# A change to a kernel

A Trainium2 kernel in Tile for eight cores. Each change is traced through the code before it is run; then its result is given, and at the end why.

## The inputs

From the reference program:

~~~python
D_MODEL = 1024
BATCH = 1
SEQ = 256
DEPTH = 2
CHUNK = 64
D_MIX = D_MODEL
D_MLSTM = D_MIX // 2
N_MLSTM_HEADS = 4
DH_MLSTM = D_MLSTM // N_MLSTM_HEADS
D_LRU = D_MIX - D_MLSTM
N_LRU_BLOCKS = 8
DB_LRU = D_LRU // N_LRU_BLOCKS
CONV_WIDTH = 4
LRU_C = 8.0
D_FF = 2816
N_EXPERTS = 8
TOP_K = 2
N_DENSE = (DEPTH + 1) // 2
N_MOE = DEPTH // 2
EPS = 1e-6
SPLITS = (D_MLSTM, 2 * D_MLSTM, 3 * D_MLSTM, 4 * D_MLSTM,
          4 * D_MLSTM + N_MLSTM_HEADS, 4 * D_MLSTM + 2 * N_MLSTM_HEADS,
          4 * D_MLSTM + 2 * N_MLSTM_HEADS + D_LRU)
D_IN = 4 * D_MLSTM + 2 * N_MLSTM_HEADS + 2 * D_LRU
kernel_name = 'hybrid_mlstm_rglru_moe_trunk'
~~~

The reference program's inputs, by name, type and shape, before any split over the cores:

~~~text
x: bfloat16 [1, 256, 1024]
c: bfloat16 [1, 1024]
w_ada: bfloat16 [2, 1024, 6144]
b_ada: bfloat16 [2, 6144]
g_norm_mix: bfloat16 [2, 1024]
g_norm_ffn: bfloat16 [2, 1024]
w_in: bfloat16 [2, 1024, 3080]
w_conv_qk: bfloat16 [2, 4, 1024]
b_conv_qk: bfloat16 [2, 1024]
b_gates: bfloat16 [2, 8]
w_conv_lru: bfloat16 [2, 4, 512]
b_conv_lru: bfloat16 [2, 512]
w_lru_a: bfloat16 [2, 8, 64, 64]
b_lru_a: bfloat16 [2, 512]
w_lru_x: bfloat16 [2, 8, 64, 64]
b_lru_x: bfloat16 [2, 512]
lru_lambda: bfloat16 [2, 512]
g_mix_out: bfloat16 [2, 1024]
w_out: bfloat16 [2, 1024, 1024]
w_ff_gate: bfloat16 [1, 1024, 2816]
w_ff_up: bfloat16 [1, 1024, 2816]
w_ff_down: bfloat16 [1, 2816, 1024]
w_router: bfloat16 [1, 1024, 8]
b_router: bfloat16 [1, 8]
w_exp_gate: bfloat16 [1, 8, 1024, 2816]
w_exp_up: bfloat16 [1, 8, 1024, 2816]
w_exp_down: bfloat16 [1, 8, 2816, 1024]
g_final: bfloat16 [1024]
~~~

## The kernel

This version passes the check below. Parts that the changes do not touch are left out, as marked.

~~~python
import math
import concourse.bass as bass
from concourse import mybir
BF = mybir.dt.bfloat16
F32 = mybir.dt.float32
AF = mybir.ActivationFunctionType
OP = mybir.AluOpType
AX = mybir.AxisListType
GROUPS = [list(range(8))]
ALL = ("core_a", "core_b", "hbm")
D = 1024
T = 256
FF = 2816
FFS = 352
EPS = 1e-6
NEG = -1e30
CAP = 96
SET6 = "natural_log_exp_and_others"
SET18 = "silu_and_others"
SETE = "exp_and_others"
SETQ = "sqrt_and_others"
FT = [(0, 128), (128, 128), (256, 96)]
# ... lines 23 to 44 left out
def kernel(tc, ins, outs):
    nc = tc.nc
    out = outs[0][0]
    V, S, P, G, SP = nc.vector, nc.scalar, nc.tensor, nc.gpsimd, nc.sync
# ... lines 49 to 59 left out
    with ExitStack() as es:
        cst = es.enter_context(tc.sbuf_pool(name="cst", bufs=1))
        wk = es.enter_context(tc.sbuf_pool(name="wk", bufs=1))
        big = es.enter_context(tc.sbuf_pool(name="big", bufs=33))
        pp = es.enter_context(tc.psum_pool(name="pp", bufs=8))
        def ps(shape, dt=F32):
            return pp.tile(shape, dt, name="ps", tag="ps")
        ET = mybir.EngineType
        es.enter_context(tc.manual_schedule(engines={ET.PE, ET.Activation, ET.DVE, ET.SP, ET.Pool}))
        def w2(shape, dt, name, bufs=None):
            tag = {"tg": "ri", "tu": "g2", "me": "sge", "fm": "u", "fb": "gl", "ig": "row", "fg": "row", "th": "sge", "fa": "row", "Bc": "row", "cr": "row", "Mr": "row", "mt": "row", "yo": "qx", "hsel": "Wt", "act0": "qk0", "act1": "qk1", "act2": "zp0"}.get(name, name)
            return wk.tile(shape, dt, name=name, tag=tag, bufs=bufs or (4 if tag == "row" else 2 if tag in ("qx", "ri", "sge", "g2", "mact", "selt") else 1))
        ident_src = cst.tile([128, 128], BF, name="onesb")
        onesb = ident_src
        prowA = cst.tile([16, 128], BF, name="prowA")
        prowA2 = cst.tile([10, 128], BF, name="prowA2")
        V.memset(prowA[:], 0.0)
        prow = cst.tile([40, 128], BF, name="prow")
        V.memset(prow[:], 0.0)
        def ld(dst, src, eng=None):
            return (eng or SP).dma_start(out=dst, in_=src)
        def after(d, gate):
            tc.add_manual_dep(d.ins, gate.ins.name, mybir.DependencyInfo(mybir.DependencyClass.Sync, mybir.DependencyReason.DATA), reason="gate")
            return d
        xmsg0 = cst.tile([128, 286], BF, name="xmsg0")
        xin = cst.tile([128, 2, 128], BF, name="xin")
        prowC = cst.tile([8, 128], BF, name="prowC")
# ... lines 87 to 91 left out
        adaA = big.tile([128, 2, 8, 128], BF, name="adaA", tag="s4k")
# ... lines 93 to 98 left out
        def load_ada(lst, l, n, base, i0, i1):
            for i in range(i0, i1):
                t = big.tile([128, 8, 256], BF, name=f"ada{l}_{i}", tag="s4k")
                ld(t[:], ins["w_ada"][l][:, bass.ds(sp_pid * n + (base + 256 * i), 256)].rearrange("(k p) f -> p k f", p=128))
                lst.append(t)
        wins, wouts = [], []
        def alloc_layer_in(l):
            wa = big.tile([128, 8, 256], BF, name=f"wina{l}", tag="s4k")
            wb = big.tile([128, 8, 194], BF, name=f"winb{l}", tag="s4k")
            wk_ = cst.tile([128, 8, 128], BF, name=f"wink{l}")
            wins.append((wa, wb, wk_))
        def load_layer_in(l, part, gate=None):
            src = ins["w_in"][l].rearrange("(k p) f -> p k f", p=128)
            wa, wb, wk_ = wins[l]
            if part == 0:
                g = [ld(wb[:, :, 0:128], src[:, :, bass.ds(sp_h * 128 + 1024, 128)]),
                     ld(wb[:, :, 128:192], src[:, :, bass.ds(sp_pid * 64 + 1536, 64)])]
            else:
                g = [ld(wa[:, :, 0:64], src[:, :, bass.ds(sp_pid * 64 + 2056, 64)]),
                     ld(wa[:, :, 64:128], src[:, :, bass.ds(sp_pid * 64 + 2568, 64)]),
                     ld(wa[:, :, 128:256], src[:, :, bass.ds(sp_h * 128, 128)]),
                     ld(wk_[:], src[:, :, bass.ds(sp_h * 128 + 512, 128)])]
            if gate is not None:
                after(g[0], gate)
        def load_layer_out(l):
            wo = cst.tile([128, 8, 128], BF, name=f"wout{l}")
            ld(wo[0:64], ins["w_out"][l, 0:512, :].rearrange("(r i) f -> i r f", i=64))
            ld(wo[64:128], ins["w_out"][l, 512:1024, :].rearrange("(r i) f -> i r f", i=64))
            wouts.append(wo)
        bgr = cst.tile([1, 16], BF, name="bgr")
# ... lines 129 to 132 left out
        onesf = cst.tile([128, 128], F32, name="onesf")
        V.memset(onesf[:], 1.0)
        identf = cst.tile([128, 128], F32, name="identf")
        G.affine_select(out=identf[:], in_=onesf[:], pattern=[[-1, 128]], compare_op=OP.is_equal, fill=0.0, base=0, channel_multiplier=1)
        identb = cst.tile([128, 128], BF, name="identb")
        G.affine_select(out=identb[:], in_=onesb[:], pattern=[[-1, 128]], compare_op=OP.is_equal, fill=0.0, base=0, channel_multiplier=1)
        cq = ins["w_conv_qk"].rearrange("l j f -> (l j) f")
        wlru = cst.tile([64, 2, 128], BF, name="wlru")
        ghm = cst.tile([1, 2, 64], BF, name="ghm")
        brr = cst.tile([1, 8], BF, name="brr")
        gfr = cst.tile([1, 128], BF, name="gfr")
# ... lines 144 to 154 left out
        def load_gu(dst, nm, gate=None):
            for k0, k1 in ((0, 5), (5, 8)):
                t = big.tile([128, k1 - k0, FFS], BF, name=f"{nm}{k0}", tag="s4k")
                d = ld(t[:], ins[nm][0].rearrange("(k p) f -> p k f", p=128)[:, k0:k1])
                if gate is not None and k0 == 0:
                    after(d, gate)
                dst += [t[:, k - k0, :] for k in range(k0, k1)]
        def load_ffn_rest(gate):
            load_gu(wfu, "w_ff_up", gate)
            for i0, i1 in ((0, 2), (2, 3)):
                t = big.tile([128, i1 - i0, D], BF, name=f"wfd{i0}", tag="s4k")
                for i in range(i0, i1):
                    o, n = FT[i]
                    ld(t[0:n, i - i0, :], ins["w_ff_down"][0, o:o + n, :])
                    wfd.append(t[:, i - i0, :])
        weg, weu, wed = [], [], []
        nexp = [0]
        def load_exp(n, gate=None):
            first = gate is not None
            for _ in range(n):
# ... lines 175 to 179 left out
                if w < 2:
                    wt, nm = ((weg, "w_exp_gate"), (weu, "w_exp_up"))[w]
                    t = big.tile([128, 8, 256], BF, name=f"{nm}{j}", tag="s4k")
                    wt.append(t)
                    d = ld(t[:], ins[nm][0, 0, :, 256 * j:256 * j + 256].rearrange("(k p) f -> p k f", p=128))
                else:
                    t = big.tile([128, 2, D], BF, name=f"wed{j}", tag="s4k")
# ... lines 187 to 191 left out
        upb = cst.tile([128, 128], BF, name="upb")
        G.affine_select(out=upb[:], in_=onesb[:], pattern=[[1, 128]], compare_op=OP.is_gt, fill=0.0, base=0, channel_multiplier=-1)
        maskp = cst.tile([128, 128], BF, name="maskp")
        V.memset(maskp[:], 0.0)
        G.affine_select(out=maskp[:], in_=maskp[:], pattern=[[1, 128]], compare_op=OP.is_ge, fill=-NEG, base=0, channel_multiplier=-1)
        zer = cst.tile([128, 1], F32, name="zer")
        V.memset(zer[:], 0.0)
        upf = cst.tile([128, 128], F32, name="upf")
        G.affine_select(out=upf[:], in_=onesf[:], pattern=[[1, 128]], compare_op=OP.is_ge, fill=0.0, base=0, channel_multiplier=-1)
        iota = cst.tile([128, CAP], BF, name="iota")
        G.iota(iota[:], pattern=[[1, CAP]], base=0, channel_multiplier=0, allow_small_or_imprecise_dtypes=True)
        qtr = cst.tile([128, 1], F32, name="qtr")
        V.memset(qtr[:], 0.25)
        epst = cst.tile([128, 1], F32, name="epst")
        V.memset(epst[:], EPS)
        bgc = cst.tile([1, 2, 194], BF, name="bgc")
        V.memset(bgc[:], 0.0)
        dyn = cst.tile([128, 1], F32, name="dyn")
# ... lines 210 to 212 left out
        condb = cst.tile([128, 8], BF, name="condb")
        S.activation(condb[:], pt[:, 0:8], AF.Silu)
        S.preload_act_table_set(SET6)
        parA = cst.tile([128, 16], F32, name="parA")
        def warm(n):
            pd = ps([128, T])
            for _ in range(n):
                P.matmul(pd[:, 0:T], lhsT=onesb[:], rhs=identf[:].bitcast(BF), start=True, stop=True)
        def allgather(dst, src, pat="R p f -> S p R f"):
            dst, src = (ap if ap.dtype == F32 else ap.bitcast(F32) for ap in (dst, src))
            with tc.collective(replica_groups=GROUPS, shared_outs=[dst], sems=1) as cc:
                n = cc.remote_dma_broadcast_einops(dst, src, remote_sem=cc.sems[0], repeat=pat)
                cc.wait_inc(cc.sems[0], n, acquire=[dst])
        def alltoall(dst, src, pat="R p S f -> S p R f"):
            with tc.collective(replica_groups=GROUPS, shared_outs=[dst], sems=1) as cc:
                n = cc.remote_dma_broadcast_einops(dst, src, remote_sem=cc.sems[0], rearrange=pat)
                cc.wait_inc(cc.sems[0], n, acquire=[dst])
        warm(8)
        own = cst.tile([128, 12], F32, name="own")
        def gemv(cols, pm):
            for i, w in enumerate(cols):
                for k in range(8):
                    P.matmul(pm[:, i:i + 1], lhsT=w[:, k, :], rhs=condb[:, k:k + 1], start=(k == 0), stop=(k == 7))
        mod0 = cst.tile([128, 48], F32, name="mod0")
        mod1 = cst.tile([128, 48], F32, name="mod1")
        def pick(l, c0, c1):
            m = (mod0, mod1)[l]
            V.tensor_copy(own[:, 6 * l + c0:6 * l + c1], m[:, 8 * c0:8 * c1].rearrange("p (c j) -> p c j", j=8)[:, :, bass.ds(v_pid, 1)].rearrange("p c j -> p (c j)"))
        Gs = cst.tile([128, 4], F32, name="Gs")
        def mkG(l, f):
            V.scalar_tensor_tensor(Gs[:, 2 * l + f:2 * l + f + 1], own[:, 6 * l + 3 * f + 1:6 * l + 3 * f + 2], 1.0, parA[:, 12 + 2 * f + l:13 + 2 * f + l], op0=OP.add, op1=OP.mult)
        m2 = cst.tile([128, 6], F32, name="m2")
        xT = cst.tile([128, T], F32, name="xT")
# ... lines 246 to 248 left out
        V.tensor_copy(xT[:], px[:].rearrange("p a t -> p (a t)"))
        sq0 = w2([128, T], BF, "sq")
        S.activation(sq0[:], xT[:], AF.Square)
        pt = ps([128, 32], BF)
        P.transpose(pt[:, 0:16], prowA[0:16, :], identb[0:16, 0:16])
# ... lines 254 to 259 left out
        def send_x(gi):
            w = (286, 274, 262)[gi]
            msg = xmsg0 if gi == 0 else w2([128, w], BF, "xmsg")
            if gi:
                sq = w2([128, T], BF, "sq")
                S.activation(sq[:], xT[:], AF.Square)
            else:
                sq = sq0
            V.tensor_scalar(msg[:, 0:256], xT[:], Gs[:, gi:gi + 1], None, op0=OP.mult)
            pq = ps([128, 2])
            for a in range(2):
                P.matmul(pq[:, a:a + 1], lhsT=sq[:, 128 * a:128 * a + 128], rhs=onesb[:, 0:1], start=True, stop=True)
            c = (0, 3, 6)[gi]
            V.tensor_copy(msg[:, 256:258], own[:, c:c + 1].to_broadcast([128, 2]))
# ... lines 274 to 276 left out
            ev = wk.tile([128, 8, w], BF, name="xev", tag="ev", bufs=2)
# ... lines 278 to 283 left out
        par = cst.tile([128, 40], F32, name="par")
        V.tensor_copy(par[:], pt[:, 0:40])
        sp_t = cst.tile([64, 2], F32, name="sp_t")
        S.activation(sp_t[:], par[0:64, 34:36], AF.Abs)
        S.activation(sp_t[:], sp_t[:], AF.Exp, scale=-1.0)
        S.activation(sp_t[:], sp_t[:], AF.Ln, bias=1.0)
        mxl = cst.tile([64, 2], F32, name="mxl")
        V.tensor_scalar(mxl[:], par[0:64, 34:36], -1.0, 0.0, op0=OP.mult, op1=OP.max)
        cs8 = cst.tile([64, 2], F32, name="cs8")
        V.tensor_tensor(cs8[:], mxl[:], sp_t[:], op=OP.add)
        V.tensor_scalar(cs8[:], cs8[:], -4.0, None, op0=OP.mult)
        nbl = cst.tile([128, 2], F32, name="nbl")
        V.tensor_scalar(nbl[:], par[:, 30:32], 0.5, None, op0=OP.mult)
        hgl = cst.tile([128, 2], F32, name="hgl")
        V.tensor_scalar(hgl[64:128, :], par[64:128, 36:38], 0.5, None, op0=OP.mult)
        wsum = cst.tile([128, 6], F32, name="wsum")
        V.tensor_reduce(wsum[:, 0:4], par[:, 0:16].rearrange("p (g j) -> p g j", j=4), axis=AX.X, op=OP.add)
        V.tensor_reduce(wsum[0:64, 4:6], par[0:64, 20:28].rearrange("p (g j) -> p g j", j=4), axis=AX.X, op=OP.add)
        def diags(l, E):
            dg = cst.tile([128, 2, 4, 128], BF, name="dg")
            dgl = cst.tile([64, 4, 64], BF, name="dgl")
            for j in range(4):
                c = 20 + 4 * l + j
                E.tensor_scalar(dgl[:, j, :], identb[0:64, 0:64], par[0:64, c:c + 1], None, op0=OP.mult)
            for gi in range(2):
                for j in range(4):
                    c = 8 * gi + 4 * l + j
                    E.tensor_scalar(dg[:, gi, j, :], identb[:], par[:, c:c + 1], None, op0=OP.mult)
            return dg, dgl
        ghb = cst.tile([128, 2, 64], F32, name="ghb")
        gfb = cst.tile([128, 128], F32, name="gfb")
        def late_rows():
            pg = ps([128, 128])
            P.matmul(pg[:, 0:128], lhsT=onesb[0:1, :], rhs=ghm[:].rearrange("p l f -> p (l f)"), start=True, stop=True)
            V.tensor_scalar(ghb[:].rearrange("p l f -> p (l f)"), pg[:, 0:128], 0.5, None, op0=OP.mult)
        def late_rows2():
            pg = ps([128, 128])
            P.matmul(pg[:, 0:128], lhsT=onesb[0:1, :], rhs=gfr[:], start=True, stop=True)
            V.tensor_copy(gfb[:], pg[:, 0:128])
        def pick_gates(ev, l):
            wb = wins[l][1]
            V.tensor_copy(wb[:, :, 192:193], ev[:, :, bass.ds(v_h + (262 + 8 * l), 1)])
            V.tensor_copy(wb[:, :, 193:194], ev[:, :, bass.ds(v_h + (266 + 8 * l), 1)])
        def rstd_ln(parts, n, name):
            ss = w2([128, 2], F32, name + "ss")
            g = V.tensor_reduce(ss[:], parts.rearrange("p r a -> p a r"), axis=AX.X, op=OP.add)
            lnv = w2([128, 2], F32, name + "ln")
            S.activation(lnv[:], ss[:], AF.Ln, scale=1.0 / n, bias=epst[:])
            return lnv, g
        def rstd_exp(lnv, name):
            rs = w2([128, 2], F32, name + "rs")
            S.activation(rs[:], lnv[:], AF.Exp, scale=-0.5)
            return rs
        def bcast_rows(col):
            pb = ps([128, T])
            for a in range(2):
                P.matmul(pb[:, 128 * a:128 * a + 128], lhsT=col[:, a:a + 1].to_broadcast([128, 128]), rhs=identf[:], start=True, stop=True)
            return pb
        def vo_shift(l, lhs):
            pr = ps([128, 194])
            for k in range(8):
                P.matmul(pr[:, 0:194], lhsT=lhs(k).to_broadcast([128, 128]), rhs=wins[l][1][:, k, :], start=(k == 0), stop=False)
            P.matmul(pr[:, 0:194], lhsT=onesb[0:1, :], rhs=bgc[:, l, :], start=False, stop=True)
            shv = w2([128, 194], F32, "shv")
            S.activation(shv[:], pr[:, 0:194], AF.Copy)
            return shv
        def mixer(l, ev, dgs, first=False, shv=None):
# ... lines 351 to 358 left out
            NT = T + 1
            pvo = []
            def z_vo(a):
                p = ps([128, 194])
                for k in range(8):
                    P.matmul(p[:, 0:194], lhsT=ev[:, k, 128 * a:128 * a + 128], rhs=wb[:, k, :], start=(k == 0), stop=(k == 7))
                pvo.append(p)
            z_vo(0)
            pb = bcast_rows(lnv)
            rb = w2([128, T], F32, "rb")
            S.activation(rb[:], pb[:, 0:T], AF.Exp, scale=-0.5)
            rs = rstd_exp(lnv, "nrm")
            z_vo(1)
# ... lines 372 to 377 left out
            S.activation(fa[:], gif[:, 1, :], AF.Abs)
            S.activation(fa[:], fa[:], AF.Exp, scale=-1.0)
            S.activation(fa[:], fa[:], AF.Ln, bias=1.0)
            S.preload_act_table_set(SETE)
# ... lines 382 to 392 left out
            V.tensor_scalar(zl[:, 0:3], sc[0:64, 2:3].to_broadcast([64, 3]), -1.0, None, op0=OP.mult)
            gl = w2([128, T], F32, "gl")
            V.tensor_tensor(gl[64:128, :], px[64:128, 0:T], rb[64:128, :], op=OP.mult)
            V.scalar_tensor_tensor(cb[0:64, 2:3], sc[0:64, 2:3], wsum[0:64, 4 + l:5 + l], par[0:64, 28 + l:29 + l], op0=OP.mult, op1=OP.add)
            pz, zps, pcvs, ths, qk = [], [], [], [], []
            def z_qk(gi):
                pq = ps([128, NT])
                for k in range(8):
                    P.matmul(pq[:, 0:NT], lhsT=(wk_[:, k, :] if gi else wa[:, k, 128:256]), rhs=ev[:, k, 0:NT], start=(k == 0), stop=(k == 7))
                pz.append(pq)
            def zp_qk(gi):
                V.tensor_copy(sc[:, gi:gi + 1], pz[gi][:, T:NT])
                zp = w2([128, 3 + T], BF, f"zp{gi}")
                V.tensor_tensor(zp[:, 3:3 + T], pz[gi][:, 0:T], rb[:], op=OP.mult)
                V.tensor_scalar(zp[:, 0:3], sc[:, gi:gi + 1].to_broadcast([128, 3]), -1.0, None, op0=OP.mult)
                V.scalar_tensor_tensor(cb[:, gi:gi + 1], sc[:, gi:gi + 1], wsum[:, 2 * gi + l:2 * gi + l + 1], par[:, 16 + 2 * gi + l:17 + 2 * gi + l], op0=OP.mult, op1=OP.add)
                V.tensor_scalar(cbh[:, gi:gi + 1], cb[:, gi:gi + 1], 0.5, None, op0=OP.mult)
                zps.append(zp)
            def conv_qk(gi):
                pcv = ps([128, T])
                for j in range(4):
                    P.matmul(pcv[:, 0:T], lhsT=dg[:, gi, j, :], rhs=zps[gi][:, j:j + T], start=(j == 0), stop=(j == 3))
                th = w2([128, T], F32, "th")
                S.activation(th[:], pcv[:, 0:T], AF.Tanh, scale=0.5, bias=cbh[:, gi:gi + 1])
                pcvs.append(pcv)
                ths.append(th)
            def silu_qk():
                qxs = []
                for gi in range(2):
                    qx = w2([128, T], F32, "qx")
                    V.tensor_scalar(qx[:], pcvs[gi][:, 0:T], cb[:, gi:gi + 1], None, op0=OP.add)
                    qxs.append(qx)
                for gi in range(2):
                    qt = w2([128, T], BF, f"qk{gi}")
                    V.scalar_tensor_tensor(qt[:], ths[gi][:], 1.0, qxs[gi][:], op0=OP.add, op1=OP.mult)
                    qk.append(qt)
# ... lines 429 to 433 left out
            S.activation(xcb[:], pcl[:, 0:T], AF.Identity, bias=cb[0:64, 2:3])
            glb = w2([128, T], F32, "glb")
            G.tensor_scalar(glb[64:128, :], gl[64:128, :], sc[64:128, 2:3], None, op0=OP.add)
            kk = math.sqrt(2.0 / math.pi)
            g2 = w2([128, T], F32, "g2")
            S.activation(g2[64:128, :], gl[64:128, :], AF.Square, bias=sc[64:128, 2:3])
            G.tensor_scalar(g2[64:128, :], g2[64:128, :], 0.044715 * kk, kk, op0=OP.mult, op1=OP.add)
            G.tensor_tensor(g2[64:128, :], g2[64:128, :], glb[64:128, :], op=OP.mult)
            so = w2([128, 2, 64], F32, "so")
            zp_qk(0)
# ... lines 444 to 457 left out
            for a in range(2):
                V.scalar_tensor_tensor(v1[:, a, 0:128], pvo[a][:, 0:128], rs[:, a:a + 1], shv[:, 0:128], op0=OP.mult, op1=OP.add)
            S.activation(so[:], so[:], AF.Tanh, scale=0.5)
            zp_qk(1)
            pri = ps([128, T])
            P.matmul(pri[:, 0:T], lhsT=wlru[:, l, :], rhs=xcb[:], start=True, stop=True)
            ri = w2([128, T], F32, "ri")
            S.activation(ri[:], pri[:, 0:T], AF.Tanh, scale=0.5, bias=nbl[:, l:l + 1])
            pC = bcast_rows(cc)
            Mr = w2([128, 384], F32, "Mrep")
# ... lines 468 to 472 left out
            aa = w2([64, T], F32, "aa")
            S.activation(aa[:], ri[0:64, :], AF.Exp, scale=cs8[:, l:l + 1], bias=cs8[:, l:l + 1])
            a2 = w2([64, T], F32, "a2")
            G.tensor_scalar(a2[:], aa[:], 0.9999999, None, op0=OP.min)
            G.tensor_tensor(a2[:], a2[:], aa[:], op=OP.mult)
            S.activation(g2[64:128, :], g2[64:128, :], AF.Tanh)
            G.tensor_scalar(g2[64:128, :], g2[64:128, :], 1.0, None, op0=OP.add)
            G.tensor_tensor(g2[64:128, :], g2[64:128, :], glb[64:128, :], op=OP.mult)
            silu_qk()
            pcol = ps([128, 2])
# ... lines 483 to 490 left out
            Wt = w2([128, 384], F32, "Wt")
            S.activation(Wt[:, 0:256], Mr[:, 0:256], AF.Exp, scale=-1.0, bias=cc_[:, 0:1])
            S.activation(Wt[:, 256:384], Mr[:, 256:384], AF.Exp, scale=-1.0, bias=cc_[:, 1:2])
            S.preload_act_table_set(SET6)
            S.activation(emn[:], emn[:], AF.Exp, scale=-1.0)
            Pt = w2([128, 384], BF, "Pt")
            V.tensor_tensor(Pt[:], pS[:, 0:384], Wt[:], op=OP.mult)
            u = w2([64, T], F32, "u")
            V.scalar_tensor_tensor(u[:], ri[64:128, :], 1.0, xc[:], op0=OP.add, op1=OP.mult)
            if first:
                late_rows()
            S.activation(a2[:], a2[:], AF.Ln, scale=-0.25, bias=qtr[0:64, :])
            S.activation(a2[:], a2[:], AF.Exp, scale=0.5)
            pv = ps([128, 2, 129])
            P.matmul(pv[:, 0, :], lhsT=Pt[:, 0:128], rhs=v1[:, 0, :], start=True, stop=True)
# ... lines 506 to 517 left out
            ssm = w2([128, 2], F32, "ssm")
            junk = w2([128, 128], F32, "junk")
            for a in range(2):
                S.activation(junk[:], pv[:, a, 0:128], AF.Square, accum_out=ssm[:, a:a + 1])
            V.tensor_tensor(u[:], u[:], a2[:], op=OP.mult)
            hs = w2([64, T], F32, "hs")
            V.tensor_tensor_scan(hs[:], aa[:], u[:], 0.0, op0=OP.mult, op1=OP.add)
            V.scalar_tensor_tensor(ssm[:], dn[:], 1e-36, ssm[:], op0=OP.max, op1=OP.add)
            S.activation(ssm[:], ssm[:], AF.Ln, scale=1.0 / 128)
            S.activation(ssm[:], ssm[:], AF.Exp, scale=-0.5)
            V.scalar_tensor_tensor(g2[64:128, :], g2[64:128, :], 0.5, hs[:], op0=OP.mult, op1=OP.mult)
            sl = w2([128, T], BF, "sl")
            S.activation(sl[64:128, :], g2[64:128, :], AF.Square)
            msg = w2([128, 268], BF, "mmsg")
            hm = w2([128, 2, 64], BF, "hm")
# ... lines 533 to 540 left out
            V.tensor_scalar(msg[64:128, 0:256], g2[64:128, :], par[64:128, 36 + l:37 + l], None, op0=OP.mult)
            S.activation(msg[0:64, 0:256], pt_[:].rearrange("p a t -> p (a t)"), AF.Copy)
            if first:
                V.tensor_tensor(msg[:, 260:268].bitcast(F32), pm2[0][:, 0:4], parA2[:, 0:4], op=OP.add)
# ... lines 545 to 548 left out
        def finish_mixer(l, msg, mid):
            w = 268 if l == 0 else 260
            ev = wk.tile([128, 8, w], BF, name="mev", tag="ev", bufs=2)
# ... lines 552 to 566 left out
            warm(8)
            fb = w2([128, T], F32, "fb")
            S.activation(fb[:], pb[:, 0:T], AF.Copy, scale=own[:, 6 * l + 2:6 * l + 3])
            V.scalar_tensor_tensor(xT[:], pm[:, 0:T], own[:, 6 * l + 2:6 * l + 3], xT[:], op0=OP.mult, op1=OP.add)
            t = w2([128, T], F32, "fm")
            V.tensor_tensor(t[:], pl[:, 0:T], fb[:], op=OP.mult)
            V.tensor_tensor(xT[:], xT[:], t[:], op=OP.add)
            return gate
# ... lines 575 to 590 left out
        parA2 = cst.tile([128, 10], F32, name="parA2")
        def rest_gemv(part):
            if part == 0:
                pt = ps([128, 10], BF)
                P.transpose(pt[:, 0:10], prowA2[:, :], identb[0:10, 0:10])
                V.tensor_copy(parA2[:], pt[:, 0:10])
            pm = ps([128, 6])
            gemv([t[:, :, 128 * i:128 * i + 128] for t in (adaC if part else adaB) for i in range(2)], pm)
            return pm
        msg, sent = mixer(0, ev, dgs, first=True)
        load_ffn_rest(sent)
        def mid0():
            alloc_layer_in(1)
            pick_gates(ev, 1)
            late_rows2()
            warm(11)
# ... lines 607 to 617 left out
        bff = cst.tile([128, 6], F32, name="bff")
        NT = T + 1
        for i, (o, n) in enumerate(FT):
            pgu = []
            for gi, wt in enumerate((wfg, wfu)):
# ... lines 623 to 626 left out
                if i == 0 and gi == 0:
                    pb = bcast_rows(lnv)
                    S.activation(rb[:], pb[:, 0:T], AF.Exp, scale=-0.5)
                    S.preload_act_table_set(SET18)
            tg = w2([128, T], F32, "tg")
# ... lines 632 to 641 left out
        fmsg = cst.tile([128, 8, T], BF, name="fmsg", tag="am")
        pds = {}
        def down(c, i):
            o, n = FT[i]
            if i == 0:
                pds[c] = ps([128, T])
            P.matmul(pds[c][:, 0:T], lhsT=wfd[i][0:n, 128 * c:128 * c + 128], rhs=act[i][0:n, :], start=(i == 0), stop=(i == 2))
# ... lines 649 to 651 left out
        for c in range(8):
            for i in range(2 if c < 6 else 0, 3):
                down(c, i)
            if c % 2:
                sent = S.activation(fmsg[:, c, :], pds[c][:, 0:T], AF.Copy)
            else:
                V.tensor_copy(fmsg[:, c, :], pds[c][:, 0:T])
        fev = cst.tile([128, 8, T], BF, name="fev", tag="ae")
# ... lines 660 to 666 left out
        shb = cst.tile([128, 8], BF, name="shb")
# ... lines 668 to 677 left out
        wrf = cst.tile([128, 8], F32, name="wrf")
        V.tensor_copy(wrf[:], xmsg0[:, 278:286])
        msg, sent = mixer(1, ev, dgs, shv=shv1)
        load_exp(3, sent)
        pqr = []
        def mid1():
            pq = ps([128, 26])
            P.matmul(pq[:, 18:26], lhsT=own[:, 9:10].to_broadcast([128, 128]), rhs=wrf[:], start=True, stop=True)
            pqr.append(pq)
            warm(10)
        finish_mixer(1, msg, mid1)
        em = cst.tile([128, 308], BF, name="em")
        xg = wk.tile([128, T], F32, name="xg", tag="gl")
        sq = w2([128, T], BF, "sq")
        S.activation(sq[:], xT[:], AF.Square)
        V.tensor_scalar(xg[:], xT[:], Gs[:, 3:4], None, op0=OP.mult)
        ptk = ps([128, 2, 128])
        for a in range(2):
            P.transpose(ptk[:, a, :], xg[:, 128 * a:128 * a + 128], identf[:])
        pq = pqr[0]
        for a in range(2):
            P.matmul(pq[:, a:a + 1], lhsT=sq[:, 128 * a:128 * a + 128], rhs=onesb[:, 0:1], start=True, stop=True)
            P.matmul(pq[:, 2 + 8 * a:10 + 8 * a], lhsT=xg[:, 128 * a:128 * a + 128], rhs=wrf[:], start=True, stop=True)
        S.activation(em[:, 0:256], ptk[:].rearrange("p a t -> p (a t)"), AF.Copy)
        S.preload_act_table_set(SETQ)
        sent = V.tensor_copy(em[:, 256:308].bitcast(F32), pq[:, 0:26])
        eev = wk.tile([128, 8, 308], BF, name="eev", tag="ev", bufs=2)
        allgather(eev[:], em[:])
        load_exp(33, sent)
        xtok = wk.tile([128, 2, 128], F32, name="xtok", tag="xc")
        ptk = ps([128, 2, 128])
        for a in range(2):
            P.transpose(ptk[:, a, :], xT[:, 128 * a:128 * a + 128], identf[:])
        V.tensor_copy(xtok[:], ptk[:])
        pl = ps([128, 136])
        P.matmul(pl[:, 0:8], lhsT=onesb[0:1, :], rhs=brr[:], start=True, stop=True)
        P.matmul(pl[:, 8:136], lhsT=mod1[:, 47:48].to_broadcast([128, 128]), rhs=identf[:], start=True, stop=True)
        gt7 = cst.tile([128, 128], F32, name="gt7")
        brb = cst.tile([128, 8], F32, name="brb")
        V.tensor_copy(brb[:], pl[:, 0:8])
        V.tensor_copy(gt7[:], pl[:, 8:136])
        warm(29)
        lgb = cst.tile([128, 8], F32, name="lgb")
        st = eev[:, :, 256:308].bitcast(F32)
        red = cst.tile([128, 26], F32, name="red")
        stt = st.rearrange("p r c -> p c r")
        V.tensor_reduce(red[:, 0:2], stt[:, 0:2, :], axis=AX.X, op=OP.add)
        rms = cst.tile([128, 2], F32, name="rms")
        S.activation(rms[:], red[:, 0:2], AF.Sqrt, scale=1.0 / D, bias=epst[:])
        S.preload_act_table_set(SET18)
        V.tensor_reduce(red[:, 2:26], stt[:, 2:26, :], axis=AX.X, op=OP.add)
        V.tensor_tensor(lgb[:], red[:, 18:26], brb[:], op=OP.add)
        lg = cst.tile([128, 2, 8], F32, name="lg")
        mx = cst.tile([128, 2, 8], F32, name="mx")
        rs2 = cst.tile([128, 2], F32, name="rs2")
        for a in range(2):
            V.scalar_tensor_tensor(lg[:, a, :], lgb[:], rms[:, a:a + 1], red[:, 2 + 8 * a:10 + 8 * a], op0=OP.mult, op1=OP.add)
        for a in range(2):
            V.max(mx[:, a, :], lg[:, a, :])
        own_l = lg[:, :, bass.ds(v_pid, 1)].rearrange("p a o -> p (a o)")
        maskb2 = cst.tile([128, 2], BF, name="maskb2")
        V.tensor_tensor(maskb2[:], own_l, mx[:, :, 1], op=OP.is_ge)
        V.reciprocal(rs2[:], rms[:])
        mask = cst.tile([128, 2], F32, name="mask")
        V.tensor_tensor(mask[:], own_l, mx[:, :, 1], op=OP.is_ge)
        mrs = cst.tile([128, 2], F32, name="mrs")
        V.tensor_tensor(mrs[:], mask[:], rs2[:], op=OP.mult)
        ppos = ps([128, 3])
        P.matmul(ppos[:, 0:1], lhsT=upb[:], rhs=maskb2[:, 0:1], start=True, stop=True)
        P.matmul(ppos[:, 1:2], lhsT=upb[:], rhs=maskb2[:, 1:2], start=True, stop=False)
        P.matmul(ppos[:, 1:2], lhsT=onesb[:], rhs=maskb2[:, 0:1], start=False, stop=True)
        P.matmul(ppos[0:1, 2:3], lhsT=maskb2[:, 0:1], rhs=onesb[:, 0:1], start=True, stop=False)
        P.matmul(ppos[0:1, 2:3], lhsT=maskb2[:, 1:2], rhs=onesb[:, 0:1], start=False, stop=True)
        warm(4)
        pos = cst.tile([128, 2], F32, name="pos")
        cnt = cst.tile([1, 1], mybir.dt.int32, name="cnt")
        gate = cst.tile([128, 2], F32, name="gate")
        ymsg = cst.tile([128, 8, 2, 128], BF, name="ymsg", tag="am")
        acts = wk.tile([128, 22, CAP], BF, name="acts", tag="ev", bufs=2)
        def moe_pass(base):
            if base:
                posb = w2([128, 2], F32, "posb")
                V.tensor_scalar(posb[:], pos[:], -float(base), None, op0=OP.add)
            else:
                posb = ppos
            sel = w2([128, 2, CAP], BF, "sel")
            selg = w2([128, 2, CAP], BF, "selg")
            for a in range(2):
                V.tensor_scalar(sel[:, a, :], iota[:], posb[:, a:a + 1], mrs[:, a:a + 1], op0=OP.is_equal, op1=OP.mult)
            if not base:
                gd = cst.tile([128, 2], F32, name="gd")
                V.scalar_tensor_tensor(gd[:], own_l, 2.0, mx[:, :, 0], op0=OP.mult, op1=OP.subtract)
                V.tensor_tensor(gd[:], gd[:], mx[:, :, 1], op=OP.subtract)
                V.tensor_tensor(gd[:], gd[:], rs2[:], op=OP.mult)
            hsel = w2([128, 8, CAP], BF, "hsel")
            for c0, c1 in ((0, 4), (4, 6), (6, 8)):
                pge = ps([128, c1 - c0, CAP])
                for j in range(c0, c1):
                    for a in range(2):
                        P.matmul(pge[:, j - c0, :], lhsT=eev[:, j, 128 * a:128 * a + 128], rhs=sel[:, a, :], start=(a == 0), stop=(a == 1))
                if c0 == 4:
                    for j in range(2):
                        S.activation(hsel[:, 4 + j, :], pge[:, j, :], AF.Identity, bias=mod1[:, 28 + j:29 + j])
                else:
                    for k in range(c0, c1, 2):
                        V.tensor_tensor(hsel[:, k:k + 2, :], pge[:, k - c0:k - c0 + 2, :], mod1[:, 24 + k:26 + k, None].to_broadcast([128, 2, CAP]), op=OP.add)
            if not base:
                S.activation(gd[:], gd[:], AF.Tanh, scale=0.5)
                V.tensor_copy(cnt[:], ppos[0:1, 2:3])
                V.tensor_copy(pos[:], ppos[:, 0:2])
                posb = pos
                V.tensor_scalar(gate[:], gd[:], 1.0, 0.5, op0=OP.add, op1=OP.mult)
                V.tensor_tensor(gate[:], gate[:], mask[:], op=OP.mult)
            for a in range(2):
                V.tensor_scalar(selg[:, a, :], iota[:], posb[:, a:a + 1], gate[:, a:a + 1], op0=OP.is_equal, op1=OP.mult)
            selT = w2([CAP, 2, 128], BF, "selT")
            yT = [ps([128, CAP]) for _ in range(4)]
            def down4(j):
                for m in range(2):
                    for c in range(4):
                        P.matmul(yT[c][:, 0:CAP], lhsT=wed[j][:, m, 128 * c:128 * c + 128], rhs=acts[:, 2 * j + m, :], start=(j == 0 and m == 0), stop=(j == 10 and m == 1))
            for j in range(11):
                pg = ps([128, 2, 2, CAP])
                for gi, wt in enumerate((weg, weu)):
                    for m in range(2):
                        for k in range(8):
                            P.matmul(pg[:, gi, m, :], lhsT=wt[j][:, k, 128 * m:128 * m + 128], rhs=hsel[:, k, :], start=(k == 0), stop=(k == 7))
                e = w2([128, 2, CAP], F32, "me")
                S.activation(e[:], pg[:, 0], AF.Silu)
                V.tensor_tensor(acts[:, 2 * j:2 * j + 2, :], pg[:, 1], e[:], op=OP.mult)
                if j:
                    down4(j - 1)
                if j == 2:
                    psT = ps([CAP, 2, 128], BF)
                    for a in range(2):
                        P.transpose(psT[:, a, :], selg[:, a, :], identb[:])
                    V.tensor_copy(selT[:], psT[:])
            ysT = w2([128, 8, CAP], BF, "ysT", bufs=1)
            ysS = w2([CAP, 8, 128], BF, "ys", bufs=1)
            def cp(c, dst, src, sc=None):
                if c % 2:
                    S.activation(dst, src, AF.Copy, **({} if sc is None else {"scale": sc}))
                elif sc is None:
                    V.tensor_copy(dst, src)
                else:
                    V.tensor_scalar(dst, src, sc, None, op0=OP.mult)
            def gtf(c):
                return mod1[:, 40 + c:41 + c]
            def last(c, inner={}):
                p = ps([128, CAP])
                for i in range(22):
                    if i in inner:
                        inner[i]()
                    if c == 4 and i == 20:
                        down4(10)
                        for q in range(4):
                            cp(q, ysT[:, q, :], yT[q][:, 0:CAP], gtf(q))
                    P.matmul(p[:, 0:CAP], lhsT=wed[i // 2][:, i % 2, 128 * c:128 * c + 128], rhs=acts[:, i, :], start=(i == 0), stop=(i == 21))
                yT.append(p)
                cp(c, ysT[:, c, :], p[:, 0:CAP], gtf(c))
            def turn(c0, c1):
                p = ps([CAP, c1 - c0, 128], BF)
                for c in range(c0, c1):
                    P.transpose(p[:, c - c0, :], ysT[:, c, :], identb[:])
                cp(c1 // 2, ysS[:, c0:c1, :], p[:])
            def scatter(c, on=None):
                p = ps([128, 2, 128])
                for a in range(2):
                    P.matmul(p[:, a, :], lhsT=selT[:, a, :], rhs=ysS[:, c, :], start=True, stop=True)
                if base:
                    V.tensor_tensor(ymsg[:, c], p[:], ymsg[:, c], op=OP.add)
                else:
                    cp(c if on is None else on, ymsg[:, c], p[:])
            last(4)
            last(5, {9: lambda: turn(0, 2), 13: lambda: turn(2, 4)})
            scatter(0)
            scatter(1)
            last(6, {0: lambda: scatter(2), 4: lambda: scatter(3), 8: lambda: turn(4, 6), 21: lambda: scatter(4)})
            p = ps([CAP, 128])
            for i in range(22):
                P.matmul(p[:, 0:128], lhsT=acts[:, i, :], rhs=wed[i // 2][:, i % 2, 896:1024], start=(i == 0), stop=(i == 21))
                if i == 1:
                    scatter(5)
                if i == 9:
                    turn(6, 7)
                if i == 16:
                    scatter(6, 1)
            V.tensor_tensor(ysS[:, 7, :], p[:, 0:128], gt7[0:CAP, :], op=OP.mult)
            for a in range(2):
                p = ps([128, 128])
                P.matmul(p[:], lhsT=selT[:, a, :], rhs=ysS[:, 7, :], start=True, stop=True)
                if base:
                    V.tensor_tensor(ymsg[:, 7, a, :], p[:], ymsg[:, 7, a, :], op=OP.add)
                else:
                    cp(a, ymsg[:, 7, a, :], p[:])
        moe_pass(0)
        cv = nc.values_load(cnt[0:1, 0:1], min_val=0, max_val=256)
        with tc.If(cv > CAP, preferred_fallthrough_block=True):
            moe_pass(CAP)
            moe_pass(2 * CAP)
        yev = cst.tile([128, 8, 256], BF, name="yev", tag="ae")
        alltoall(yev[:], ymsg[:].rearrange("p s a f -> p s (a f)"))
        S.preload_act_table_set(SETQ)
        ysum = wk.tile([128, 2, 128], F32, name="ysum", tag="gl")
        xf = wk.tile([128, 2, 128], F32, name="xf", tag="u")
        xp = wk.tile([128, 128], F32, name="xp", tag="glb")
        om = cst.tile([128, 260], BF, name="om")
        ssf = om[:, 256:260].bitcast(F32)
        for r in range(4, 8):
            G.tensor_tensor(xp[:], yev[:, r, 128:256], xtok[:, 1, :] if r == 4 else xp[:], op=OP.add)
        V.tensor_reduce(ysum[:, 0, :], yev[:, :, 0:128].rearrange("p r f -> p f r"), axis=AX.X, op=OP.add)
        V.tensor_tensor(xf[:, 0, :], ysum[:, 0, :], xtok[:, 0, :], op=OP.add)
        V.tensor_reduce(ysum[:, 1, :], yev[:, 0:4, 128:256].rearrange("p r f -> p f r"), axis=AX.X, op=OP.add)
        G.tensor_tensor(om[:, 0:128], xf[:, 0, :], gfb[:], op=OP.mult)
        V.tensor_tensor(xf[:, 1, :], ysum[:, 1, :], xp[:], op=OP.add)
        V.tensor_tensor(om[:, 128:256], xf[:, 1, :], gfb[:], op=OP.mult)
        for a in range(2):
            junk = w2([128, 128], F32, ("junk", "fb")[a])
            S.activation(junk[:], xf[:, a, :], AF.Square, accum_out=ssf[:, a:a + 1])
        oev = wk.tile([128, 8, 260], BF, name="oev", tag="ev", bufs=2)
        allgather(oev[:], om[:])
        ssr = w2([128, 2], F32, "oss")
        V.tensor_reduce(ssr[:], oev[:, :, 256:260].bitcast(F32).rearrange("p r a -> p a r"), axis=AX.X, op=OP.add)
        rsf = w2([128, 2], F32, "ors")
        S.activation(rsf[:], ssr[:], AF.Sqrt, scale=1.0 / D, bias=epst[:])
        V.reciprocal(rsf[:], rsf[:])
        osb = cst.tile([128, 2, D], BF, name="osb", tag="am")
        for a in range(2):
            for q in range(2):
                src = oev[:, 4 * q:4 * q + 4, 128 * a:128 * a + 128]
                dst = osb[:, a, 512 * q:512 * q + 512].rearrange("p (r f) -> p r f", r=4)
                if a == q == 0:
                    S.activation(dst[:, 2:4], src[:, 2:4], AF.Copy, scale=rsf[:, 0:1])
                    V.tensor_scalar(dst[:, 0:2], src[:, 0:2], rsf[:, 0:1], None, op0=OP.mult)
                else:
                    V.tensor_scalar(dst, src, rsf[:, a:a + 1], None, op0=OP.mult)
                SP.dma_start(out=out[128 * a:128 * a + 128, 512 * q:512 * q + 512], in_=osb[:, a, 512 * q:512 * q + 512])
~~~

## The check

Each version is built for the chip and then run in the instruction-level simulator with its race detector on. The run must end, and the outputs must be finite and agree with the reference within bounds. A version can fail by a data race, a semaphore race, a deadlock, NaN or inf, wrong values, a read of memory that it has not written, or a refusal by the build. The simulator fills memory that was never written with NaN and refuses most reads of bytes that still belong to an earlier tile. Tile gives a tile its slot at its first write; tiles of one tag take their slots in the order in which the code first writes them, while other ready work may be reordered; a deadlock over slots is found when the kernel is built. The race detector takes semaphore waits and drains, with what follows from them, as order. Queue order serves between TensorE's matmuls and transposes, except in the row-tile case below; on another engine it does not order a compute instruction's write after an earlier compute instruction's read, whatever the distance. It also counts as data races, when nothing orders them, two engines on one PSUM bank and 32-partition quadrant, reads included; two matmuls from different row tiles of one tiling mode into one bank and quadrant; and two Pool instructions in which different Q7 cores both read or both write the same 16 partitions, the cores being counted from each operand's start partition. A wait on an engine's compute instruction covers its earlier compute instructions. Most reads of SBUF or PSUM bytes last written under another tensor's name are refused, padding included.

## Change 1, to the kernel above

~~~diff
--- before.py
+++ after.py
@@ -878,22 +878,22 @@
         yev = cst.tile([128, 8, 256], BF, name="yev", tag="ae")
         alltoall(yev[:], ymsg[:].rearrange("p s a f -> p s (a f)"))
         S.preload_act_table_set(SETQ)
-        ysum = wk.tile([128, 2, 128], F32, name="ysum", tag="gl")
-        xf = wk.tile([128, 2, 128], F32, name="xf", tag="u")
-        xp = wk.tile([128, 128], F32, name="xp", tag="glb")
+        ysum = [wk.tile([128, 128], F32, name=f"ysum{a}", tag=("gl", "xl")[a]) for a in range(2)]
+        xf = [wk.tile([128, 128], F32, name=f"xf{a}", tag=("u", "glb")[a]) for a in range(2)]
+        xp = w2([128, 128], F32, "fb")
         om = cst.tile([128, 260], BF, name="om")
         ssf = om[:, 256:260].bitcast(F32)
         for r in range(4, 8):
             G.tensor_tensor(xp[:], yev[:, r, 128:256], xtok[:, 1, :] if r == 4 else xp[:], op=OP.add)
-        V.tensor_reduce(ysum[:, 0, :], yev[:, :, 0:128].rearrange("p r f -> p f r"), axis=AX.X, op=OP.add)
-        V.tensor_tensor(xf[:, 0, :], ysum[:, 0, :], xtok[:, 0, :], op=OP.add)
-        V.tensor_reduce(ysum[:, 1, :], yev[:, 0:4, 128:256].rearrange("p r f -> p f r"), axis=AX.X, op=OP.add)
-        G.tensor_tensor(om[:, 0:128], xf[:, 0, :], gfb[:], op=OP.mult)
-        V.tensor_tensor(xf[:, 1, :], ysum[:, 1, :], xp[:], op=OP.add)
-        V.tensor_tensor(om[:, 128:256], xf[:, 1, :], gfb[:], op=OP.mult)
+        V.tensor_reduce(ysum[0][:], yev[:, :, 0:128].rearrange("p r f -> p f r"), axis=AX.X, op=OP.add)
+        V.tensor_reduce(ysum[1][:], yev[:, 0:4, 128:256].rearrange("p r f -> p f r"), axis=AX.X, op=OP.add)
+        V.tensor_tensor(xf[0][:], ysum[0][:], xtok[:, 0, :], op=OP.add)
+        V.tensor_tensor(xf[1][:], ysum[1][:], xp[:], op=OP.add)
+        V.tensor_tensor(om[:, 0:128], xf[0][:], gfb[:], op=OP.mult)
+        V.tensor_tensor(om[:, 128:256], xf[1][:], gfb[:], op=OP.mult)
         for a in range(2):
-            junk = w2([128, 128], F32, ("junk", "fb")[a])
-            S.activation(junk[:], xf[:, a, :], AF.Square, accum_out=ssf[:, a:a + 1])
+            junk = w2([128, 128], F32, "junk")
+            S.activation(junk[:], xf[a][:], AF.Square, accum_out=ssf[:, a:a + 1])
         oev = wk.tile([128, 8, 260], BF, name="oev", tag="ev", bufs=2)
         allgather(oev[:], om[:])
         ssr = w2([128, 2], F32, "oss")
@@ -907,8 +907,8 @@
                 src = oev[:, 4 * q:4 * q + 4, 128 * a:128 * a + 128]
                 dst = osb[:, a, 512 * q:512 * q + 512].rearrange("p (r f) -> p r f", r=4)
                 if a == q == 0:
-                    S.activation(dst[:, 2:4], src[:, 2:4], AF.Copy, scale=rsf[:, 0:1])
-                    V.tensor_scalar(dst[:, 0:2], src[:, 0:2], rsf[:, 0:1], None, op0=OP.mult)
+                    S.activation(dst[:, 3:4], src[:, 3:4], AF.Copy, scale=rsf[:, 0:1])
+                    V.tensor_scalar(dst[:, 0:3], src[:, 0:3], rsf[:, 0:1], None, op0=OP.mult)
                 else:
                     V.tensor_scalar(dst, src, rsf[:, a:a + 1], None, op0=OP.mult)
                 SP.dma_start(out=out[128 * a:128 * a + 128, 512 * q:512 * q + 512], in_=osb[:, a, 512 * q:512 * q + 512])
~~~

### Trace

1. Hunk one, tiles. `ysum` becomes two [128,128] F32 tiles under tags "gl" and "xl". `xf` becomes two tiles under tags "u" and "glb". `xp` moves from tag "glb" to `w2([128, 128], F32, "fb")`. All are in pool `wk`.
   Hunk one, instructions. Both reduces now come before both adds on VectorE. The product `om[:, 0:128]` moves from GpSimd to VectorE. Both squares use the name "junk" where the second used "fb".
   Hunk two. The first output quarter is split 3 to 1 between VectorE and ScalarE where it was 2 to 2. No PSUM bank and no explicit semaphore is touched anywhere.

2. Tag resolution for `xp`. `w2` maps names through a dictionary that contains `"fb": "gl"`, so the tile named "fb" gets tag "gl". Its buffer count is `bufs or (4 if tag == "row" else 2 if tag in ("qx", "ri", "sge", "g2", "mact", "selt") else 1)`. The tag "gl" is in neither case, so the count is 1. The pool is `wk`, opened with `bufs=1`.
   `ysum[0]` is `wk.tile(..., tag=("gl", "xl")[0])`, which is tag "gl" in the same pool, with the default of one buffer. Thus `xp` and `ysum[0]` compete for one slot. Tiles of [128, 256] F32 have used that slot before, at 1024 bytes per partition. Two tiles of 512 bytes would fit in those bytes, but a slot holds one tile at a time, so the size gives no second place.

3. Who gets the slot first? Slots are given at the first write, in the order in which the code writes the tiles. The `tile()` call for `ysum[0]` comes first, but that does not decide it. The first write of `xp` is the r=4 trip of the GpSimd loop, `G.tensor_tensor(xp[:], yev[:, 4, 128:256], xtok[:, 1, :])`. Trips r=5, 6 and 7 then read and rewrite `xp`. Only after the loop does the code write `ysum[0]`, with `V.tensor_reduce(ysum[0][:], ...)`. So `xp` takes the slot, and `ysum[0]` must wait until `xp` is released.
   Earlier holders of "gl" in the printed lines are `gl`, `fb` and `xg`. The last reads of `xg` are the transposes and router matmuls before the expert pass, and those do not depend on this tail. The slot can therefore reach `xp`.

4. When is `xp` released? It is released after all its accessors. The four GpSimd trips are followed by one more reader, `V.tensor_tensor(xf[1][:], ysum[1][:], xp[:], op=OP.add)`. On VectorE the new code order is:
   - reduce into `ysum[0]`
   - reduce into `ysum[1]`
   - add into `xf[0]`
   - add into `xf[1]`, the last reader of `xp`
   - the two products into `om`

   The first item needs the slot that only the fourth item frees.

5. Can the fourth item run ahead of the first? By data alone it could: it needs `ysum[1]` and `xp`, and not `ysum[0]`. If ready work on VectorE could be reordered, the scheduler might issue the second reduce and the `xf[1]` add, and then give the slot to `ysum[0]`. However, the kernel enters `tc.manual_schedule(engines={ET.PE, ET.Activation, ET.DVE, ET.SP, ET.Pool})`. The set names DVE, so by that line VectorE's instructions stand in the written order. The Trainium skill also describes VectorE's queue as strict FIFO, so an instruction waiting at its head is not passed by a later one.
   The cycle is then closed: the `ysum[0]` reduce waits for the release of `xp`, that release waits for the `xf[1]` add, and the add stands behind the reduce in the same queue.

6. Did the earlier arrangement have this cycle? There `xp` was under "glb" and `ysum` alone was under "gl". The later "fb" scratch tile took "gl" only after the add into `xf[:, 1, :]` had read `ysum`, with no VectorE instruction behind it that the wait needed. The cycle is therefore new, and it comes from the name "fb" given to `xp`.

7. The other tags. `xf[0]` takes "u", whose mixer reader is the scan into `hs`, long finished. `xf[1]` takes "glb", whose mixer readers are GpSimd products, also finished. `xp` no longer sits in "glb", so no second conflict arises there. Tag "xl" is not used in the printed lines, so whether it is an existing tag cannot be told. If it is new, it adds about 512 bytes per partition. `ysum[1]` shares it with no other tile of this tail.
   "junk" is now taken twice under one buffer, by two ScalarE squares. Nothing reads the first one afterwards, so its release needs only the first square, which is ahead in the same queue.

8. Operands and coverage. The moved `om[:, 0:128]` product reads SBUF tiles `xf[0]` and `gfb`, both starting at partition 0, so it has no quadrant mismatch. `gfb` is written by `late_rows2` under its own name. `yev` and `xtok` are written before this region by the exchange and by `V.tensor_copy(xtok[:], ptk[:])`. All 256 columns of `om` and both `ssf` entries are still written before the gather.
   In hunk two, `dst[:, 0:3]` and `dst[:, 3:4]` together cover r = 0 to 3 exactly once, and both carry `rsf[:, 0:1]`. The DMA still follows both writes. Values are unchanged in meaning.

9. Weighing. Steps 7 and 8 leave no fault in the split, the scratch tile or the moved product. The slot cycle of steps 2 to 5 does not depend on timing: it follows from the one-buffer tag "gl", the write order and the written VectorE order, and it would be found while the kernel is built, before any value exists. The only way out would be a reordering of VectorE work, which the manual schedule line speaks against. The forecast is a deadlock over the "gl" slot between `xp` and `ysum[0]`.

Verdict before the run: it deadlocks (chance of passing: 5 in 100).

### Result

The version deadlocked.

~~~text
concourse.bass_interp.DeadlockException: Deadlock detected!
Tile ysum0_3505 (needed by I-3515, InstTensorReduce from kernel.py::888) is waiting for a slot of tag 'gl' of pool 'wk' (bufs=1); all of that tag's slots are held by fb_3509.
If the tiles on a line above must be live at the same time, raise bufs= for their tag or give some of them another tag.
Core 0, ins I-3516, InstTensorReduce from kernel.py::889 deadlocked waiting for instruction I-3515, InstTensorReduce from kernel.py::888 to start in instruction I-3516
Core 0, ins I-3517, InstTensorTensor from kernel.py::890 deadlocked waiting for instruction I-3515, InstTensorReduce from kernel.py::888 to complete in instruction I-3517
Core 0, ins I-3517, InstTensorTensor from kernel.py::890 deadlocked waiting for instruction I-3516, InstTensorReduce from kernel.py::889 to start in instruction I-3517
Core 0, ins I-3518, InstTensorTensor from kernel.py::891 deadlocked waiting for instruction I-3516, InstTensorReduce from kernel.py::889 to complete in instruction I-3518
Core 0, ins I-3518, InstTensorTensor from kernel.py::891 deadlocked waiting for instruction I-3517, InstTensorTensor from kernel.py::890 to start in instruction I-3518
Core 0, ins I-3519, InstTensorTensor from kernel.py::892 deadlocked waiting for instruction I-3517, InstTensorTensor from kernel.py::890 to complete in instruction I-3519
Core 0, ins I-3519, InstTensorTensor from kernel.py::892 deadlocked waiting for instruction I-3518, InstTensorTensor from kernel.py::891 to start in instruction I-3519
Core 0, ins I-3520, InstTensorTensor from kernel.py::893 deadlocked waiting for instruction I-3518, InstTensorTensor from kernel.py::891 to complete in instruction I-3520
Core 0, ins I-3520, InstTensorTensor from kernel.py::893 deadlocked waiting for instruction I-3519, InstTensorTensor from kernel.py::892 to start in instruction I-3520
Core 0, ins I-3522, InstActivation from kernels/t
~~~

## Trying a fix

Steps 2 to 5 found it: `fb_3509` is `xp`, holding "gl"; `ysum0_3505` is wanted by I-3515 (line 888). I-3518 (line 891), the last reader of `xp`, stands behind it through I-3516 and I-3517. `xp` needs another tag; "sq" is free by then.

~~~diff
--- before.py
+++ after.py
@@ -881,5 +881,5 @@
         ysum = [wk.tile([128, 128], F32, name=f"ysum{a}", tag=("gl", "xl")[a]) for a in range(2)]
         xf = [wk.tile([128, 128], F32, name=f"xf{a}", tag=("u", "glb")[a]) for a in range(2)]
-        xp = w2([128, 128], F32, "fb")
+        xp = w2([128, 128], F32, "sq")
         om = cst.tile([128, 260], BF, name="om")
         ssf = om[:, 256:260].bitcast(F32)
~~~

`xp` then waits only for the last `sq`, which the matmuls into `pq` read before the expert pass. It fills exactly the 512 bytes per partition of a [128, 256] BF tile, so that tag does not grow, and "gl" is left to `ysum[0]`. The two reduces and both adds can proceed. The open risk is tag "xl" of `ysum[1]`: it may be new and exceed space, or likely be a finished mixer tile. Chance of passing: 90 in 100.

The patched version passed the check.

The pass confirms that `xp` under "sq" cures the deadlock with all hunks of change 1 in place; the patched version was not run on a chip. Only the tag named by "fb" is given up. "`xp` then waits only for the last `sq`" holds for the slot alone: its first write also waits for `yev`. "likely be a finished mixer tile" guesses at left-out lines; the pass shows only that "xl" is no obstacle.

## Why change 1 failed

The rule that decides the case is in the check's description: Tile gives a tile its slot at its first write, not at the `tile()` call. With one buffer, the later tile's first write must not stand ahead of the earlier tile's last use on an engine kept in written order, nor may that use depend on the write.

On a chip. The build stops while the instructions are being ordered, so no program exists and nothing reaches a chip.

The trace in hindsight. The forecast was right. Step 2 decided it by carrying "fb" through the dictionary to "gl" with one buffer; steps 3 to 5 closed the cycle by first write, last reader and DVE order. Step 6 correctly names what protected the earlier arrangement.

Step 7 names only the mixer's use of tag "u" and misses a later holder: `w2` maps "fm" in `finish_mixer` to "u". That tile is last read by the add into `xT`, before the expert pass, so it blocks nothing here.

To carry over. When a change gives a tile a name that a helper maps to a shared tag, resolve the tag and its buffer count, then check that no use of the earlier-written tile that must end before the slot is free stands behind the later tile's first write on an engine kept in written order, or depends on that write.
